# First modulation stage: latent shift and scale rows broadcast on chip through TensorE instead of a DRAM round trip

A Trainium2 kernel in raw Bass, reviewed for correctness before it was run.

## The reference

~~~python
import jax, jax.numpy as jnp
from jax import lax
import numpy as np
D_MODEL = 1024
BATCH = 1
SEQ = 1024
DEPTH = 2
GRID_W = 64
CTX_LEN = 256
N_EVEN = (DEPTH + 1) // 2
N_ODD = DEPTH // 2
MOD_CHUNKS = 6
EPS = 1e-6
CHUNK = 128
GMLP_GROUP_W = 128
D_GMLP = D_MODEL // 2
GMLP_GROUPS = D_GMLP // GMLP_GROUP_W
FOURIER_GROUP_W = 128
D_FOURIER = D_MODEL // 2
FOURIER_GROUPS = D_FOURIER // FOURIER_GROUP_W
EVEN_IN = 2 * D_GMLP + D_FOURIER
EVEN_MIX = D_GMLP + D_FOURIER
HEAD_DIM = 64
N_HEADS = (D_MODEL // 2) // HEAD_DIM
N_KV_HEADS = 2
Q_PER_KV = N_HEADS // N_KV_HEADS
WINDOW = 128
ATT_BLOCK = 128
AXIS_DIM = HEAD_DIM // 2
ROPE_BASE = 10000.0
D_CONV = D_MODEL // 2
CONV_WIDTH = 3
Q_W = N_HEADS * HEAD_DIM
KV_W = N_KV_HEADS * HEAD_DIM
ODD_SPLITS = (Q_W, Q_W + KV_W, Q_W + 2 * KV_W, Q_W + 2 * KV_W + D_CONV, Q_W + 2 * KV_W + 2 * D_CONV)
ODD_IN = Q_W + 2 * KV_W + 3 * D_CONV
ODD_MIX = Q_W + D_CONV
N_EXPERTS = 64
TOP_K = 6
D_EXPERT = 256
D_SHARED = 256
ROUTED_SCALE = 2.5
EXPERT_BLOCK = 128
kernel_name = "hybrid_gmlp_fourier_swa_conv_moe_dit"
def rms_norm(x, g):
    xf = x.astype(jnp.float32)
    y = xf * lax.rsqrt(jnp.mean(xf * xf, axis=-1, keepdims=True) + EPS)
    return (y * g.astype(jnp.float32)).astype(x.dtype)
def modulation(cond, w, b):
    m = jax.nn.silu(cond) @ w + b
    return jnp.split(m[..., None, :], MOD_CHUNKS, axis=-1)
def modulate(h, shift, scale):
    return h * (1 + scale) + shift
def axial_rope_tables(n_tok):
    rows = n_tok // GRID_W
    r = jnp.repeat(jnp.arange(rows, dtype=jnp.float32), GRID_W)
    col = jnp.tile(jnp.arange(GRID_W, dtype=jnp.float32), rows)
    inv = ROPE_BASE ** (-jnp.arange(0, AXIS_DIM, 2, dtype=jnp.float32) / AXIS_DIM)
    ang = jnp.stack([r[:, None] * inv, col[:, None] * inv], axis=1)
    return jnp.cos(ang), jnp.sin(ang)
def apply_axial_rope(x, cos, sin):
    b, s, h, _ = x.shape
    xr = x.reshape(b, s, h, 2, 2, AXIS_DIM // 2)
    x1, x2 = xr[..., 0, :], xr[..., 1, :]
    cs = cos[:, None].astype(x.dtype)
    sn = sin[:, None].astype(x.dtype)
    out = jnp.stack([x1 * cs - x2 * sn, x2 * cs + x1 * sn], axis=-2)
    return out.reshape(x.shape)
def heads(t, n):
    return t.reshape(t.shape[0], t.shape[1], n, HEAD_DIM)
def gmlp_spatial_gating(u, v, w_s, b_s):
    b, L, _ = u.shape
    nc = L // CHUNK
    u = jax.nn.gelu(u).reshape(b, nc, CHUNK, GMLP_GROUPS, GMLP_GROUP_W)
    vf = jax.nn.gelu(v).astype(jnp.float32).reshape(b, nc, CHUNK, GMLP_GROUPS, GMLP_GROUP_W)
    mu = jnp.mean(vf, axis=-1, keepdims=True)
    var = jnp.mean(jnp.square(vf - mu), axis=-1, keepdims=True)
    vn = ((vf - mu) * lax.rsqrt(var + 1e-5)).astype(u.dtype)
    f = jnp.einsum("gpq,bnqgc->bnpgc", w_s, vn) + b_s.T[:, :, None]
    return (u * f).reshape(b, L, D_GMLP)
def fourier_mix(f):
    b, L, _ = f.shape
    fg = f.astype(jnp.float32).reshape(b, L, FOURIER_GROUPS, FOURIER_GROUP_W)
    y = jnp.fft.fft2(fg, axes=(1, 3), norm="ortho").real
    return y.astype(f.dtype).reshape(b, L, D_FOURIER)
def even_mixer(h, w_in, w_s, b_s, w_out):
    u, v, f = jnp.split(h @ w_in, [D_GMLP, 2 * D_GMLP], axis=-1)
    mixed = jnp.concatenate([gmlp_spatial_gating(u, v, w_s, b_s), fourier_mix(f)], axis=-1)
    return mixed @ w_out
def short_conv(g_in, g_out, z_in, w):
    z = g_in * z_in
    L = z.shape[1]
    pad = CONV_WIDTH // 2
    zp = jnp.pad(z, ((0, 0), (pad, pad), (0, 0)))
    y = zp[:, 0:L] * w[0]
    for j in range(1, CONV_WIDTH):
        y = y + zp[:, j:j + L] * w[j]
    return g_out * y
def sink_softmax(parts, sink):
    m = sink
    for s in parts:
        m = jnp.maximum(m, jnp.max(s, axis=-1, keepdims=True))
    den = jnp.exp(sink - m)
    es = []
    for s in parts:
        e = jnp.exp(s - m)
        den = den + jnp.sum(e, axis=-1, keepdims=True)
        es.append(e)
    return [e / den for e in es]
def latent_window_attention(q, k, v, kc, vc, sink):
    b, s, _, dh = q.shape
    nb = s // ATT_BLOCK
    scale = dh ** -0.5
    qb = q.reshape(b, nb, ATT_BLOCK, N_KV_HEADS, Q_PER_KV, dh)
    def band(t):
        tb = t.reshape(b, nb, ATT_BLOCK, N_KV_HEADS, dh)
        tp = jnp.pad(tb, ((0, 0), (1, 1), (0, 0), (0, 0), (0, 0)))
        return jnp.concatenate([tp[:, :-2], tp[:, 1:-1], tp[:, 2:]], axis=2)
    kb, vb = band(k), band(v)
    s_band = jnp.einsum("bnqhgd,bnkhd->bnhgqk", qb, kb).astype(jnp.float32) * scale
    blk = jnp.arange(nb)[:, None, None]
    qpos = blk * ATT_BLOCK + jnp.arange(ATT_BLOCK)[None, :, None]
    kpos = (blk - 1) * ATT_BLOCK + jnp.arange(3 * ATT_BLOCK)[None, None, :]
    valid = (jnp.abs(kpos - qpos) <= WINDOW) & (kpos >= 0) & (kpos < s)
    s_band = jnp.where(valid[None, :, None, None], s_band, -jnp.inf)
    s_ctx = jnp.einsum("bnqhgd,bkhd->bnhgqk", qb, kc).astype(jnp.float32) * scale
    snk = sink.astype(jnp.float32).reshape(1, 1, N_KV_HEADS, Q_PER_KV, 1, 1)
    p_band, p_ctx = sink_softmax([s_band, s_ctx], snk)
    o = (jnp.einsum("bnhgqk,bnkhd->bnqhgd", p_band.astype(v.dtype), vb)
         + jnp.einsum("bnhgqk,bkhd->bnqhgd", p_ctx.astype(v.dtype), vc))
    return o.reshape(b, s, N_HEADS * dh)
def context_attention(qc, kc, vc, sink):
    b, lc, _, dh = qc.shape
    qg = qc.reshape(b, lc, N_KV_HEADS, Q_PER_KV, dh)
    sc = jnp.einsum("bqhgd,bkhd->bhgqk", qg, kc).astype(jnp.float32) * dh ** -0.5
    snk = sink.astype(jnp.float32).reshape(1, N_KV_HEADS, Q_PER_KV, 1, 1)
    (p,) = sink_softmax([sc], snk)
    o = jnp.einsum("bhgqk,bkhd->bqhgd", p.astype(vc.dtype), vc)
    return o.reshape(b, lc, N_HEADS * dh)
def odd_mixer(h, hc, w_in, q_g, k_g, sink, conv_w, w_out, cos, sin, ctx_out):
    q, k, v, g_in, g_out, z = jnp.split(h @ w_in, list(ODD_SPLITS), axis=-1)
    q = apply_axial_rope(rms_norm(heads(q, N_HEADS), q_g), cos, sin)
    k = apply_axial_rope(rms_norm(heads(k, N_KV_HEADS), k_g), cos, sin)
    v = heads(v, N_KV_HEADS)
    if ctx_out:
        qc, kc, vc, gc_in, gc_out, zc = jnp.split(hc @ w_in, list(ODD_SPLITS), axis=-1)
    else:
        kc, vc = jnp.split(hc @ w_in[:, Q_W:Q_W + 2 * KV_W], 2, axis=-1)
    kc = rms_norm(heads(kc, N_KV_HEADS), k_g)
    vc = heads(vc, N_KV_HEADS)
    y = jnp.concatenate([latent_window_attention(q, k, v, kc, vc, sink),
                         short_conv(g_in, g_out, z, conv_w)], axis=-1) @ w_out
    if not ctx_out:
        return y, None
    qc = rms_norm(heads(qc, N_HEADS), q_g)
    yc = jnp.concatenate([context_attention(qc, kc, vc, sink),
                          short_conv(gc_in, gc_out, zc, conv_w)], axis=-1) @ w_out
    return y, yc
def swiglu(x, w1, w3, w2):
    return (jax.nn.silu(x @ w1) * (x @ w3)) @ w2
def routed_experts(xf, idx, gates, w1, w3, w2):
    n, d = xf.shape
    nk = n * TOP_K
    flat_e = idx.reshape(-1)
    flat_g = gates.reshape(-1)
    flat_tok = jnp.arange(nk, dtype=jnp.int32) // TOP_K
    order = jnp.argsort(flat_e)
    sorted_e = flat_e[order]
    counts = jax.ops.segment_sum(jnp.ones((nk,), jnp.int32), flat_e, num_segments=N_EXPERTS)
    padded = (counts + EXPERT_BLOCK - 1) // EXPERT_BLOCK * EXPERT_BLOCK
    pend = jnp.cumsum(padded)
    pstart = pend - padded
    start = jnp.cumsum(counts) - counts
    dest = pstart[sorted_e] + jnp.arange(nk, dtype=jnp.int32) - start[sorted_e]
    n_blocks = (nk + N_EXPERTS * (EXPERT_BLOCK - 1) + EXPERT_BLOCK - 1) // EXPERT_BLOCK
    p_rows = n_blocks * EXPERT_BLOCK
    row_tok = jnp.full((p_rows,), n, jnp.int32).at[dest].set(flat_tok[order])
    row_gate = jnp.zeros((p_rows,), xf.dtype).at[dest].set(flat_g[order])
    block_start = jnp.arange(n_blocks, dtype=jnp.int32) * EXPERT_BLOCK
    block_e = jnp.minimum(jnp.searchsorted(pend, block_start, side="right"), N_EXPERTS - 1)
    x_pad = jnp.concatenate([xf, jnp.zeros((1, d), xf.dtype)], axis=0)
    def block_fn(args):
        tok, e, g = args
        xb = x_pad[tok]
        return swiglu(xb, w1[e], w3[e], w2[e]) * g[:, None]
    yb = lax.map(block_fn, (row_tok.reshape(n_blocks, EXPERT_BLOCK), block_e,
                            row_gate.reshape(n_blocks, EXPERT_BLOCK)))
    y = jax.ops.segment_sum(yb.reshape(p_rows, d), row_tok, num_segments=n + 1)
    return y[:n]
def moe(xf, router_w, router_b, w1, w3, w2, sw1, sw3, sw2):
    scores = jax.nn.sigmoid((xf @ router_w).astype(jnp.float32))
    _, idx = lax.top_k(scores + router_b.astype(jnp.float32), TOP_K)
    g = jnp.take_along_axis(scores, idx, axis=-1)
    g = g / (jnp.sum(g, axis=-1, keepdims=True) + 1e-20) * ROUTED_SCALE
    return routed_experts(xf, idx, g.astype(xf.dtype), w1, w3, w2) + swiglu(xf, sw1, sw3, sw2)
def setup_inputs(seed: int = 0) -> dict:
    key = jax.random.key(seed)
    k = jax.random.split(key, 26)
    d = D_MODEL
    def nrm(kk, shape, scale):
        return jax.random.normal(kk, shape, jnp.float32) * scale
    return {
        "x": nrm(k[0], (BATCH, SEQ, d), 1.0),
        "c": nrm(k[1], (BATCH, d), 1.0),
        "ctx": nrm(k[2], (BATCH, CTX_LEN, d), 1.0),
        "c_ctx": nrm(k[3], (d,), 1.0),
        "ada_w": nrm(k[4], (DEPTH, d, MOD_CHUNKS * d), 0.01),
        "ada_b": nrm(k[5], (DEPTH, MOD_CHUNKS * d), 0.02),
        "norm1_g": 1.0 + nrm(k[6], (DEPTH, d), 0.02),
        "norm2_g": 1.0 + nrm(k[7], (DEPTH, d), 0.02),
        "ev_w_in": nrm(k[8], (N_EVEN, d, EVEN_IN), d ** -0.5),
        "ev_w_s": nrm(k[9], (N_EVEN, GMLP_GROUPS, CHUNK, CHUNK), CHUNK ** -0.5),
        "ev_b_s": 1.0 + nrm(k[10], (N_EVEN, GMLP_GROUPS, CHUNK), 0.02),
        "ev_w_out": nrm(k[11], (N_EVEN, EVEN_MIX, d), EVEN_MIX ** -0.5),
        "od_w_in": nrm(k[12], (N_ODD, d, ODD_IN), d ** -0.5),
        "od_q_norm_g": 1.0 + nrm(k[13], (N_ODD, HEAD_DIM), 0.02),
        "od_k_norm_g": 1.0 + nrm(k[14], (N_ODD, HEAD_DIM), 0.02),
        "od_sink": nrm(k[15], (N_ODD, N_HEADS), 0.5),
        "od_conv_w": nrm(k[16], (N_ODD, CONV_WIDTH, D_CONV), CONV_WIDTH ** -0.5),
        "od_w_out": nrm(k[17], (N_ODD, ODD_MIX, d), ODD_MIX ** -0.5),
        "router_w": nrm(k[18], (DEPTH, d, N_EXPERTS), d ** -0.5),
        "router_b": nrm(k[19], (DEPTH, N_EXPERTS), 0.01),
        "exp_w_gate": nrm(k[20], (DEPTH, N_EXPERTS, d, D_EXPERT), d ** -0.5),
        "exp_w_up": nrm(k[21], (DEPTH, N_EXPERTS, d, D_EXPERT), d ** -0.5),
        "exp_w_down": nrm(k[22], (DEPTH, N_EXPERTS, D_EXPERT, d), D_EXPERT ** -0.5),
        "sh_w_gate": nrm(k[23], (DEPTH, d, D_SHARED), d ** -0.5),
        "sh_w_up": nrm(k[24], (DEPTH, d, D_SHARED), d ** -0.5),
        "sh_w_down": nrm(k[25], (DEPTH, D_SHARED, d), D_SHARED ** -0.5),
    }
def reference(x, c, ctx, c_ctx, ada_w, ada_b, norm1_g, norm2_g,
              ev_w_in, ev_w_s, ev_b_s, ev_w_out,
              od_w_in, od_q_norm_g, od_k_norm_g, od_sink, od_conv_w, od_w_out,
              router_w, router_b, exp_w_gate, exp_w_up, exp_w_down,
              sh_w_gate, sh_w_up, sh_w_down):
    b, s, d = x.shape
    lc = ctx.shape[1]
    cos, sin = axial_rope_tables(s)
    xc = ctx
    for l in range(DEPTH):
        last = l == DEPTH - 1
        even = l % 2 == 0
        need_ctx_mix = not (last and even)
        sh1, sc1, gt1, sh2, sc2, gt2 = modulation(c, ada_w[l], ada_b[l])
        h = modulate(rms_norm(x, norm1_g[l]), sh1, sc1)
        if need_ctx_mix:
            csh1, csc1, cgt1, csh2, csc2, cgt2 = modulation(c_ctx, ada_w[l], ada_b[l])
            hc = modulate(rms_norm(xc, norm1_g[l]), csh1, csc1)
        if even:
            e = l // 2
            y = even_mixer(h, ev_w_in[e], ev_w_s[e], ev_b_s[e], ev_w_out[e])
            yc = None if last else even_mixer(hc, ev_w_in[e], ev_w_s[e], ev_b_s[e], ev_w_out[e])
        else:
            o = l // 2
            y, yc = odd_mixer(h, hc, od_w_in[o], od_q_norm_g[o], od_k_norm_g[o], od_sink[o],
                              od_conv_w[o], od_w_out[o], cos, sin, not last)
        x = x + gt1 * y
        h2 = modulate(rms_norm(x, norm2_g[l]), sh2, sc2)
        moe_args = (router_w[l], router_b[l], exp_w_gate[l], exp_w_up[l], exp_w_down[l],
                    sh_w_gate[l], sh_w_up[l], sh_w_down[l])
        if last:
            x = x + gt2 * moe(h2.reshape(b * s, d), *moe_args).reshape(b, s, d)
        else:
            xc = xc + cgt1 * yc
            h2c = modulate(rms_norm(xc, norm2_g[l]), csh2, csc2)
            tokens = jnp.concatenate([h2.reshape(b * s, d), h2c.reshape(b * lc, d)], axis=0)
            out = moe(tokens, *moe_args)
            x = x + gt2 * out[:b * s].reshape(b, s, d)
            xc = xc + cgt2 * out[b * s:].reshape(b, lc, d)
    return x
_drawn_inputs = setup_inputs
def setup_inputs(seed=0):
    import zlib
    import numpy as np
    out = dict(_drawn_inputs(seed))
    spreads = {}
    factors = {'ctx': 4.28,
     'c_ctx': 2.861,
     'norm1_g': 3.633,
     'ev_b_s': 5.468,
     'od_q_norm_g': 49.982,
     'od_k_norm_g': 48.606,
     'od_sink': 8.0,
     'norm2_g': 3.302}
    for name, (base, spread) in spreads.items():
        noise = np.random.default_rng([zlib.crc32(name.encode()), seed]).standard_normal(out[name].shape)
        drawn = base * np.exp(spread * noise) if base else spread * noise
        out[name] = __import__('jax').numpy.asarray(drawn.astype(out[name].dtype))
    for name, factor in factors.items():
        out[name] = (out[name] * factor).astype(out[name].dtype)
    return out
~~~

## The kernel before

This version passed the check below.

Parts that the change does not touch are left out, as marked.

~~~python
from contextlib import ExitStack
import numpy as np
import concourse.bass as bass
from concourse import mybir
F32, BF16, I32, U32 = mybir.dt.float32, mybir.dt.bfloat16, mybir.dt.int32, mybir.dt.uint32
ALU = mybir.AluOpType
ACT = mybir.ActivationFunctionType
AX = mybir.AxisListType
ds = bass.ds
P = 128
D = 1024
KT = D // P
SEQ, CTX = 1024, 256
LT, CT = SEQ // P, CTX // P
NT = LT + CT
TOK = SEQ + CTX
EPS = 1e-6
HALF = D // 2
EVEN_IN = 3 * HALF
HEADS, KVH, DH = 8, 2, 64
QW, KVW = HEADS * DH, KVH * DH
ODD_IN = QW + 2 * KVW + 3 * HALF
ROPE = DH // 4
NE, TOPK, DE = 64, 6, 256
SCALE_ROUTED = 2.5
MOD = 6 * D
BANK = 512
KEYS = 3 * P + CTX
MASKED = -1e30
# ... lines 30 to 32 left out
UNIT = P // 2
HALF_Y = TOK
NBLK = blocks_bound(TOK)
TABLE = NBLK + 4
DUMMY = 4 * TOK
SLOT = 2 * KT * DE + 2 * D
RING = 5
W_COLS = 20480
SHARED_AT = (0, 2 * SLOT)
FIRST_SLOT = (1, 3)
EARLY = 4
DOWN_LAG = 2
class Machine:
    def __init__(self, nc, ctx, io):
        self.nc, self.ctx, self.io, self.sems = nc, ctx, io, {}
        def sb(name, shape, dt=F32):
            return ctx.enter_context(nc.sbuf_tensor(name, shape, dt))
# ... lines 50 to 72 left out
        self.ps = ctx.enter_context(nc.psum_tensor("ps", [P, 8 * BANK], F32))
        def dram(name, shape, dt=F32):
            return nc.dram_tensor(name, shape, dt).ap()
# ... lines 76 to 82 left out
    def sem(self, name):
        if name not in self.sems:
            self.sems[name] = self.ctx.enter_context(self.nc.semaphore(name))
# ... lines 86 to 102 left out
class Choice:
# ... lines 104 to 109 left out
    def score(self, t):
        return self.slab[:, 3, t, 0:NE]
    def biased(self, t):
        return self.slab[:, 3, t, NE:2 * NE]
    def mask(self, t):
# ... lines 115 to 154 left out
class Stage:
    def __init__(self, m):
        self.m, self.nc = m, m.nc
        self.mine = []
    def signals(self, stage, names):
        return [self.own(f"{stage}_{name}") for name in names.split()]
    def own(self, name):
# ... lines 162 to 168 left out
        pass
    def dve(self, dve):
        pass
    def pe(self, pe):
        pass
class Setup(Stage):
    def __init__(self, m):
        super().__init__(m)
        self.made, self.loaded = self.signals("setup", "made loaded")
    def sync(self, sp):
        m, io = self.m, self.m.io
        sp.dma_start(m.st[:, 0:KT], io["c"].rearrange("o (p k) -> (o p) k", k=KT)).then_inc(self.loaded, 16)
        sp.dma_start(m.st[:, KT:2 * KT], io["c_ctx"].rearrange("(p k) -> p k", k=KT)).then_inc(self.loaded, 16)
    def act(self, act):
        m = self.m
        act.wait_ge(self.loaded, 32)
        act.wait_ge(self.made, 1)
        self.nc.scalar.activation(m.cond[:, :, 0:2].rearrange("p k c -> p c k"),
                                  m.st[:, 0:2 * KT].rearrange("p (c k) -> p c k", c=2), ACT.Silu)
    def pool(self, pool):
        m, nc = self.m, self.nc
        g = nc.gpsimd
        g.memset(m.cond[:, :, :], 0.0).then_inc(self.made, 1)
        g.memset(m.ident[:, :], 0.0)
        g.memset(m.ones[:, :], 1.0)
        g.memset(m.before[:, :], 1.0)
        g.memset(m.band[:, :], 0.0)
        g.iota(m.iota_e[:, :], [[1, NE]], base=0, channel_multiplier=0, allow_small_or_imprecise_dtypes=True)
        g.iota(m.iota_unit[:, :], [[UNIT, 2]], base=0, channel_multiplier=P, allow_small_or_imprecise_dtypes=True)
        g.iota(m.iota_rank[:, :], [[1, 2]], base=0, channel_multiplier=1, allow_small_or_imprecise_dtypes=True)
        pool.drain()
        g.affine_select(out=m.ident[:, :], in_=m.ident[:, :], compare_op=ALU.not_equal, fill=1.0, base=0,
                        pattern=[[-1, P]], channel_multiplier=1)
        g.affine_select(out=m.before[:, :], in_=m.before[:, :], compare_op=ALU.is_gt, fill=0.0, base=0,
                        pattern=[[1, P]], channel_multiplier=-1)
        g.affine_select(out=m.band[:, 0:P], in_=m.band[:, 0:P], compare_op=ALU.is_ge, fill=MASKED, base=0,
                        pattern=[[1, P]], channel_multiplier=-1)
        g.affine_select(out=m.band[:, 2 * P:], in_=m.band[:, 2 * P:], compare_op=ALU.is_ge, fill=MASKED, base=0,
                        pattern=[[-1, P]], channel_multiplier=1)
class Modulation(Stage):
    PAIRS = KT // 2
    COLS = 4 * BANK
    BIAS_AT, GAIN_AT, ROW_AT = 6 * KT * P, 6 * KT * P + BANK, 6 * KT * P + 2 * BANK
    def __init__(self, m, layer, norm):
        super().__init__(m)
        self.product, self.rows, self.biased, self.ready, self.stored = self.signals("mod", "product rows biased ready stored")
        self.layer, self.norm = layer, norm
        self.pair = [self.own(f"weights_part{i}") for i in range(self.PAIRS)]
    def chunk(self, k):
        home, i = (self.m.ht, k) if k < 5 else (self.m.mx, k - 5)
        return home[:, i * self.COLS:(i + 1) * self.COLS]
    def bank_row(self, at):
        return self.m.mx[:, at:at + BANK]
    def sync(self, sp):
        m, io, L = self.m, self.m.io, self.layer
        w = io["ada_w"][L].rearrange("(p k) n -> p k n", k=KT)
        for k in range(KT):
            sp.dma_start(self.chunk(k), w[:, k, 0:self.COLS]).then_inc(self.pair[k // 2], 16)
        for s in range(4):
            part = slice(32 * s, 32 * s + 32)
            sp.dma_start(self.bank_row(self.BIAS_AT)[part, :], bcast(io["ada_b"][L, s * BANK:(s + 1) * BANK], 32)).then_inc(self.rows, 16)
            sp.dma_start(self.bank_row(self.GAIN_AT)[part, :],
                         bcast(io["norm1_g"][L, (s % 2) * BANK:(s % 2 + 1) * BANK], 32)).then_inc(self.rows, 16)
        for t in range(2):
            self.norm.load_tile(sp, t)
        self.norm.load_weights(sp)
    def act(self, act):
        m, L = self.m, self.layer
        act.wait_ge(self.ready, 1)
        for s in range(4):
            act.dma_start(m.modrow[L, :, s * BANK:(s + 1) * BANK],
                          self.bank_row(self.ROW_AT)[32 * s:32 * s + 2, :]).then_inc(self.stored, 16)
        act.wait_ge(self.stored, 64)
    def pe(self, pe):
        m, te = self.m, self.nc.tensor
        for k in range(KT):
            pe.wait_ge(self.pair[k // 2], 32)
            for s in range(4):
                last = te.matmul(m.ps[32 * s:32 * s + 32, 0:BANK], m.cond[:, k, :],
                                 self.chunk(k)[:, s * BANK:(s + 1) * BANK], start=(k == 0), stop=(k == KT - 1))
        last.then_inc(self.product, 1)
    def dve(self, dve):
        m, v = self.m, self.nc.vector
        row = self.bank_row(self.ROW_AT)
        dve.wait_ge(self.rows, 128)
        dve.wait_ge(self.product, 1)
        v.tensor_tensor(row, m.bank(0), self.bank_row(self.BIAS_AT), ALU.add).then_inc(self.biased, 1)
        dve.wait_ge(self.biased, 1)
        half = slice(2 * 32, 4 * 32)
        v.scalar_tensor_tensor(row[half, :], row[half, :], 1.0, self.bank_row(self.GAIN_AT)[half, :],
                               ALU.add, ALU.mult).then_inc(self.ready, 1)
class NormIn(Stage):
    SIDE_STEPS = 2
    def __init__(self, m, layer):
        super().__init__(m)
        chunks = [m.mx[:, at:at + 4 * BANK] for at in (0, 4 * BANK, 15 * BANK)]
        self.side = SideModulation(m, self.own, 0, 1, chunks, m.w[:, 34 * BANK:35 * BANK], 6) if layer == 0 else None
        self.mods, self.x_new, self.squared, self.varied, self.rooted = self.signals("norm", "mods x_new squared varied rooted")
        self.hready, self.transposed, self.hta, self.htd = self.signals("norm", "hready transposed hta htd")
        self.rows, self.rows_out, self.mods_ctx = self.signals("in", "rows rows_out mods_ctx")
        self.layer = layer
        self.xl = [self.own(f"tile_move{i}") for i in range(2)]
        self.xs = [self.own(f"tile_move{2 + i}") for i in range(2)]
        self.wl = self.own(f"in_w")
        if layer == 0:
            self.win, self.cols, self.tiles = EVEN_IN, [(HALF, HALF)], range(NT)
        else:
            self.win, self.cols, self.tiles = ODD_IN, [(0, QW), (QW, 2 * KVW)], range(NT)
    def weights(self):
        return self.m.w[:, 0:KT * self.win].rearrange("p (k n) -> p k n", k=KT)
    def parts(self, t):
        return self.cols if self.layer == 0 or t < LT else self.cols[1:]
    def row_out(self, t, i):
        m = self.m
        if self.layer == 0:
            return m.w[:, KT * EVEN_IN + t * HALF:KT * EVEN_IN + (t + 1) * HALF]
        if i == 0:
            return m.mx[:, t * QW:(t + 1) * QW]
        return m.kv[:, t * 2 * KVW:(t + 1) * 2 * KVW]
    def load_tile(self, sp, t):
        m, io, L = self.m, self.m.io, self.layer
        tok = slice(t * P, (t + 1) * P)
        if L:
            src = m.xres[tok, :]
            sp.dma_start(self.yin(t), m.y[0][tok, :]).then_inc(self.xl[t % 2], 16)
            sp.dma_start(self.yin2(t), m.y[0][HALF_Y + t * P:HALF_Y + (t + 1) * P, :]).then_inc(self.xl[t % 2], 16)
        else:
            src = io["x"][0, tok, :] if t < LT else io["ctx"][0, t * P - SEQ:(t + 1) * P - SEQ, :]
        sp.dma_start(m.st[:, (t % 2) * D:(t % 2 + 1) * D], src).then_inc(self.xl[t % 2], 16)
    def load_rows(self, eng, row, done):
        m, L = self.m, self.layer
        if L:
            eng.dma_start(m.gt[:, row * D:(row + 1) * D], bcast(m.modrow[0, row, 5 * D:6 * D])).then_inc(done, 16)
        for i, seg in enumerate((1, 0)):
            eng.dma_start(m.bc[:, (2 * row + i) * D:(2 * row + i + 1) * D],
                          bcast(m.modrow[L, row, seg * D:(seg + 1) * D])).then_inc(done, 16)
    def load_weights(self, sp):
        win = self.m.io["ev_w_in"][0].rearrange("(p k) n -> p k n", k=KT)
        sp.dma_start(self.weights(), win).then_inc(self.wl, 16)
    def pool(self, pool):
        if self.side:
            self.side.pool(pool)
    def hrow(self, t):
        o = (4 + t % 2) * TOK
        return self.m.mx[:, o:o + D]
    def sync(self, sp):
        m, io, L = self.m, self.m.io, self.layer
        for t in self.tiles:
            if t >= 2:
                sp.wait_ge(self.hready, t - 1)
                if L:
                    sp.wait_ge(self.xs[t % 2], 16 * (t // 2))
            if L or t >= 2:
                self.load_tile(sp, t)
            if t == 1:
                self.load_rows(sp, 1, self.mods_ctx)
            if L and t >= 1:
                self.store_x(sp, t - 1)
        if L:
            self.store_x(sp, NT - 1)
            for i in range(2):
                sp.wait_ge(self.xs[i], 16 * NT // 2)
    SHARES = range(KT * ODD_IN // SLOT)
    def fetch_share(self, sp, i):
        win = self.m.io["od_w_in"][0].rearrange("(p k) n -> p (k n)", k=KT)
        part = slice(i * SLOT, (i + 1) * SLOT)
        sp.dma_start(self.m.w[:, part], win[:, part]).then_inc(self.wl, 16)
    def store_x(self, sp, t):
        m = self.m
        sp.wait_ge(self.x_new, t + 1)
        sp.dma_start(m.xres[t * P:(t + 1) * P, :],
                     m.st[:, (t % 2) * D:(t % 2 + 1) * D]).then_inc(self.xs[t % 2], 16)
    def yin2(self, t):
        o = KT * ODD_IN + (t % 2) * D
        return self.m.w[:, o:o + D]
    def yin(self, t):
        o = (6 + t % 2) * TOK
        return self.m.mx[:, o:o + D]
    def act(self, act):
        m, a = self.m, self.nc.scalar
        self.load_rows(act, 0, self.mods)
        for t in range(NT + 2):
            if t < NT:
                x = m.st[:, (t % 2) * D:(t % 2 + 1) * D]
                if self.layer:
                    act.wait_ge(self.x_new, t + 1)
                else:
                    act.wait_ge(self.xl[t % 2], 16 * (t // 2 + 1))
                act.drain()
                a.activation(m.mx[:, LT * QW:LT * QW + D], x, ACT.Square, accum_out=m.ss[:, t:t + 1]).then_inc(self.squared, 1)
                act.wait_ge(self.varied, t + 1)
                a.activation(m.rstd[:, t:t + 1], m.rstd[:, t:t + 1], ACT.Sqrt).then_inc(self.rooted, 1)
            if 1 <= t <= NT:
                u = t - 1
                act.wait_ge(self.transposed, u + 1)
                a.copy(self.ht_part(u, 0), m.bank(2 * (u % 2)).rearrange("p (k n) -> p k n", k=4)).then_inc(self.hta, 1)
            if t >= 2:
                u = t - 2
                act.wait_ge(self.rows, u + 1)
                for i in range(2 - len(self.parts(u)), 2):
                    part = self.cols[i] if len(self.cols) == 2 else self.cols[0]
                    b = self.row_bank(u, i)
                    last = a.copy(self.row_out(u, i), m.bank(b, part[1]))
                last.then_inc(self.rows_out, 1)
    def row_bank(self, t, i):
        return 4 + 2 * (t % 2) + i
    def ht_part(self, t, half):
        m = self.m
        return m.ht[:, half * 4 * TOK:(half + 1) * 4 * TOK].rearrange("p (k n) -> p k n", k=4)[:, :, t * P:(t + 1) * P]
    def dve(self, dve):
        m, v = self.m, self.nc.vector
        dve.wait_ge(self.mods, 16 * (3 if self.layer else 2))
        for t in range(NT + 1):
            if self.side:
                for q in range(1, 3):
                    if self.SIDE_STEPS * (t - 2) == KT * q:
                        self.side.take(dve, q)
            if t == LT:
                dve.wait_ge(self.mods_ctx, 16 * (3 if self.layer else 2))
            if t < NT:
                x = m.st[:, (t % 2) * D:(t % 2 + 1) * D]
                c = 0 if t < LT else 1
                if self.layer:
                    dve.wait_ge(self.xl[t % 2], 48 * (t // 2 + 1))
                    v.tensor_tensor(self.yin(t), self.yin(t), self.yin2(t), ALU.add)
                    dve.drain()
                    v.tensor_tensor(self.yin(t), self.yin(t), m.gt[:, c * D:(c + 1) * D], ALU.mult)
                    dve.drain()
                    v.tensor_tensor(x, x, self.yin(t), ALU.add).then_inc(self.x_new, 1)
                dve.wait_ge(self.squared, t + 1)
                v.tensor_scalar(m.rstd[:, t:t + 1], m.ss[:, t:t + 1], 1.0 / D, EPS, ALU.mult, ALU.add).then_inc(self.varied, 1)
                dve.wait_ge(self.rooted, t + 1)
                v.reciprocal(m.rstd[:, t:t + 1], m.rstd[:, t:t + 1])
                if t >= 2:
                    dve.wait_ge(self.transposed, t - 1)
                dve.drain()
                v.scalar_tensor_tensor(self.hrow(t), x, m.rstd[:, t:t + 1], m.bc[:, 2 * c * D:(2 * c + 1) * D],
                                       ALU.mult, ALU.mult)
                dve.drain()
                v.tensor_tensor(self.hrow(t), self.hrow(t), m.bc[:, (2 * c + 1) * D:(2 * c + 2) * D],
                                ALU.add).then_inc(self.hready, 1)
            if t >= 1:
                u = t - 1
                dve.wait_ge(self.transposed, u + 1)
                v.tensor_copy(self.ht_part(u, 1), m.bank(2 * (u % 2) + 1).rearrange("p (k n) -> p k n", k=4)).then_inc(self.htd, 1)
    def pe(self, pe):
        m, te = self.m, self.nc.tensor
        for t in range(NT + 1):
            if self.side:
                for i in range(self.SIDE_STEPS * max(t - 1, 0), min(self.SIDE_STEPS * t, self.side.steps)):
                    self.side.step(pe, i)
            if t < NT:
                pe.wait_ge(self.hready, t + 1)
                if t >= 2:
                    pe.wait_ge(self.hta, t - 1)
                    pe.wait_ge(self.htd, t - 1)
                transpose_rows(te, m, self.hrow(t), 2 * (t % 2)).then_inc(self.transposed, 1)
            if t >= 1:
# ... lines 427 to 433 left out
                for i in range(2 - len(self.parts(u)), 2):
                    c0, n = self.cols[i] if len(self.cols) == 2 else self.cols[0]
                    for k in range(KT):
                        last = te.matmul(m.bank(self.row_bank(u, i), n), m.ht[:, k * TOK + u * P:k * TOK + (u + 1) * P],
                                         self.weights()[:, k, c0:c0 + n], start=(k == 0), stop=(k == KT - 1))
                last.then_inc(self.rows, 1)
def transpose_rows(te, m, rows, bank):
    by_slab = rows.rearrange("p (c k) -> p k c", k=KT)
    for k in range(KT):
        last = te.transpose(m.ps[:, bank * BANK + k * P:bank * BANK + (k + 1) * P], by_slab[:, k, :], m.ident[:, :])
    return last
TOKEN_CHUNKS = [(0, 512), (512, 512), (1024, 256)]
class EvenProjections(Stage):
# ... lines 447 to 471 left out
    def pe(self, pe):
# ... lines 473 to 478 left out
        for q, (col, _, c0, n) in enumerate(self.chunks()):
            if q >= 6:
                pe.wait_ge(self.done, q - 5)
            for k in range(KT):
                last = te.matmul(m.bank(q % 6, n), w[:, k, col:col + P], m.ht[:, k * TOK + c0:k * TOK + c0 + n],
                                 start=(k == 0), stop=(k == KT - 1))
            last.then_inc(self.product, 1)
        pe.wait_ge(self.vn, 1)
        pe.wait_ge(self.wst_sb, 1)
# ... lines 488 to 495 left out
    def act(self, act):
        m, a = self.m, self.nc.scalar
        a.activation(self.v_rows(), self.v_rows(), ACT.Gelu_apprx_tanh).then_inc(self.gelu_v, 1)
        for q, (_, slab, c0, n) in enumerate(self.chunks()):
            if q == 12:
                act.wait_ge(self.stats, 1)
                a.activation(m.bc[:, 1024:1024 + 4 * NT], m.bc[:, 1024:1024 + 4 * NT], ACT.Sqrt).then_inc(self.std, 1)
            act.wait_ge(self.product, q + 1)
            dst = m.mx[:, slab * TOK + c0:slab * TOK + c0 + n]
            if slab < 4:
# ... lines 506 to 509 left out
    def dve(self, dve):
        m, v = self.m, self.nc.vector
        G = 4 * NT
        dve.wait_ge(self.wst, 1)
        v.tensor_copy(m.bc[:, 512:1024], m.bank(7)).then_inc(self.wst_sb, 1)
        std, stats, mean = m.bc[:, 1024:1024 + G], m.bc[:, 1088:1088 + 6 * G], m.bc[:, 1408:1408 + 2 * G]
        dve.wait_ge(self.gelu_v, 1)
# ... lines 517 to 540 left out
class Fourier(Stage):
    H = SEQ // 2
# ... lines 543 to 599 left out
    def act(self, act):
        m, a = self.m, self.nc.scalar
        for t in range(NT):
            act.wait_ge(self.channel, t + 1)
            a.copy(self.spectrum(t)[:, 0:512], m.bank(2 * (t % 2))).then_inc(self.spread_a, 1)
        for g in range(4):
            act.wait_ge(self.sine, g + 1)
            if g >= 2:
                act.wait_ge(self.folded, g - 1)
            a.copy(m.st[:, (g % 2) * 512:(g % 2 + 1) * 512], m.bank(3 * (g % 2) + 1)).then_inc(self.sin_sb, 1)
        for g in range(4):
            act.wait_ge(self.ctx_sum, g + 1)
            a.copy(m.mx[:, (4 + g) * TOK + SEQ:(5 + g) * TOK], m.bank(6 + g % 2, CTX)).then_inc(self.ctx_out, 1)
    def dve(self, dve):
        m, v, H = self.m, self.nc.vector, self.H
# ... lines 615 to 625 left out
class SideModulation:
    RING = 3
    ROW_AT = NT * NE
# ... lines 629 to 641 left out
    def pool(self, pool):
# ... lines 643 to 645 left out
        for i in range(self.steps):
            q, k = self.first + i // KT, i % KT
            if i >= self.RING:
                pool.wait_ge(self.product, i - self.RING + 1)
            g.dma_start(self.wchunk(i), w[:, k, q * 4 * BANK:(q + 1) * 4 * BANK]).then_inc(self.chunk[i % self.RING], 16)
            if i == 0:
                for s in range(4):
                    part = slice(32 * s, 32 * s + 32)
                    g.dma_start(self.row()[part, :].rearrange("p (q n) -> p q n", q=3), bcast(bias[s], 32)).then_inc(self.rows, 16)
                    of = io["norm2_g" if s < 2 else "norm1_g"][L, (s % 2) * BANK:(s % 2 + 1) * BANK]
                    g.dma_start(self.gain()[part, :], bcast(of, 32)).then_inc(self.rows, 16)
        pool.wait_ge(self.ready, 1)
        out = m.modrow[L].rearrange("r (q g n) -> g r q n", q=3, g=4)
        for s in range(4):
            g.dma_start(out[s][:, self.first:3], self.row()[32 * s:32 * s + 2, self.first * BANK:].rearrange(
                "p (q n) -> p q n", n=BANK)).then_inc(self.stored, 16)
        pool.wait_ge(self.stored, 64)
    def steps_in(self, t):
        q, part = divmod(t, 3)
        return range(KT * q + 3 * part, KT * q + min(3 * part + 3, KT)) if q < 3 else range(0)
    def step(self, pe, i):
# ... lines 667 to 671 left out
        for s in range(4):
            last = te.matmul(m.bank(self.bank)[32 * s:32 * s + 32, :], m.cond[:, k, :],
                             self.wchunk(i)[:, s * BANK:(s + 1) * BANK], start=(k == 0), stop=(k == KT - 1))
        last.then_inc(self.product, 1)
    def take(self, dve, q):
        m, v = self.m, self.nc.vector
        done = q - self.first + 1
        if done == 1:
            dve.wait_ge(self.rows, 128)
        dve.wait_ge(self.product, KT * done)
        part = self.row()[:, q * BANK:(q + 1) * BANK]
        v.tensor_tensor(part, m.bank(self.bank), part, ALU.add).then_inc(self.evacuated, 1)
# ... lines 684 to 688 left out
        if q == 2:
            last.then_inc(self.ready, 1)
class MixOut(Stage):
    def __init__(self, m, layer, tiles):
# ... lines 693 to 708 left out
    W_OUT = (19 * BANK, 0)
    W_HROW = (13 * BANK, 17 * BANK)
    W_Y = 36 * BANK
# ... lines 712 to 737 left out
    def sync(self, sp):
        m, io, L = self.m, self.m.io, self.layer
        for i, (row, seg) in enumerate(((0, 4), (0, 3), (1, 4), (1, 3))):
            sp.dma_start(m.bc[:, i * D:(i + 1) * D],
                         bcast(m.modrow[L, row, seg * D:(seg + 1) * D])).then_inc(self.mods, 16)
        for row in range(2):
            sp.dma_start(m.gt[:, row * D:(row + 1) * D],
                         bcast(m.modrow[L, row, 2 * D:3 * D])).then_inc(self.mods, 16)
        sp.dma_start(m.choice.small(m.choice.BIAS, NE), bcast(io["router_b"][L])).then_inc(self.mods, 16)
        n = self.tiles
        for t in range(n + 1):
# ... lines 749 to 765 left out
            if t == (n - 1 if self.side else n // 2):
                if self.side:
                    sp.wait_ge(self.side.product, self.side.steps)
                self.prefetch_shared(sp)
        for i in range(2):
            sp.wait_ge(self.xs[i], 8 * n)
            sp.wait_ge(self.hs[i], 8 * n)
    def act(self, act):
        m, a = self.m, self.nc.scalar
        n = self.tiles
        for t in range(n + 2):
# ... lines 777 to 783 left out
            if 1 <= t <= n:
                u = t - 1
                act.wait_ge(self.transposed, u + 1)
                a.copy(self.ht_part(u, 0), m.bank(4).rearrange("p (k n) -> p k n", k=4)).then_inc(self.hta, 1)
            if t >= 2:
                u = t - 2
# ... lines 790 to 794 left out
    def dve(self, dve):
        m, v = self.m, self.nc.vector
        n = self.tiles
        dve.wait_ge(self.mods, 112)
        for t in range(n + 1):
            if t >= 3:
# ... lines 801 to 806 left out
            if t < n:
                c = 0 if t < LT else 1
                dve.wait_ge(self.product, t + 1)
                b = 2 * (t % 2) * BANK
                v.tensor_tensor(self.ytmp(t), m.ps[:, b:b + D], m.gt[:, c * D:(c + 1) * D], ALU.mult).then_inc(self.gated_y, 1)
                dve.wait_ge(self.xl[t % 2], 16 * (t // 2 + 1))
                dve.drain()
# ... lines 814 to 833 left out
    def pe(self, pe):
# ... lines 835 to 839 left out
        for t in range(n + 2):
            if t < n:
                if t >= 2:
                    pe.wait_ge(self.gated_y, t - 1)
                for h in range(2):
                    for k in range(KT):
                        last = te.matmul(m.bank(2 * (t % 2) + h), m.mx[:, k * TOK + t * P:k * TOK + (t + 1) * P],
                                         wout[:, k, h * BANK:(h + 1) * BANK], start=(k == 0), stop=(k == KT - 1))
                last.then_inc(self.product, 1)
                if self.side:
                    for i in self.side.steps_in(t):
# ... lines 851 to 868 left out
class OddProjections(Stage):
    ROPE_AT = KT * ODD_IN
    GAIN_AT = ROPE_AT + 2 * LT * 2 * ROPE
    STD_AT = GAIN_AT + 2 * DH
    NSTD = LT * HEADS + NT * KVH
    CONV_AT = STD_AT + NSTD
    QTMP_AT = 20480 - 2 * QW
# ... lines 876 to 879 left out
    def sync(self, sp):
# ... lines 881 to 885 left out
        for j in range(3):
            sp.dma_start(m.w[:, self.CONV_AT + 4 * j:self.CONV_AT + 4 * j + 4],
                         io["od_conv_w"][0, j, :].rearrange("(m c) -> c m", c=P),
                         allow_slow_non_contiguous=True).then_inc(self.tables, 16)
    def products(self):
        base = QW + 2 * KVW
# ... lines 892 to 897 left out
    def pe(self, pe):
# ... lines 899 to 901 left out
        for n, (_, _, col, half) in enumerate(self.products()):
# ... lines 903 to 905 left out
            for k in range(KT):
                last = te.matmul(m.bank(n % 8), w[:, k, col:col + P],
                                 m.ht[:, k * TOK + half * BANK:k * TOK + (half + 1) * BANK],
                                 start=(k == 0), stop=(k == KT - 1))
            last.then_inc(self.product, 1)
    def act(self, act):
        m, a = self.m, self.nc.scalar
# ... lines 913 to 915 left out
        for i in range(4):
            for half in range(2):
                n = 6 * i + half
                act.wait_ge(self.product, n + 1)
                if i:
                    act.wait_ge(self.z_out, 2 * i)
                a.copy(m.st[:, half * BANK:(half + 1) * BANK], m.bank(n % 8)).then_inc(self.gin_out, 1)
    def dve(self, dve):
        m, v = self.m, self.nc.vector
# ... lines 925 to 988 left out
    def conv(self, dve, i, zc, yc, gin):
        m, v = self.m, self.nc.vector
        w = m.w[:, self.CONV_AT:self.CONV_AT + 12]
        for half in range(2):
            n = 6 * i + 2 + half
            dve.wait_ge(self.gin_out, 2 * i + half + 1)
            dve.wait_ge(self.product, n + 1)
            if half == 0:
                dve.drain()
# ... lines 998 to 1005 left out
        for half in range(2):
            n = 6 * i + 4 + half
            dve.wait_ge(self.product, n + 1)
            c = slice(half * BANK, (half + 1) * BANK)
            v.tensor_tensor(m.mx[:, (4 + i) * TOK + half * BANK:(4 + i) * TOK + (half + 1) * BANK], yc[:, c],
                            m.bank(n % 8), ALU.mult).then_inc(self.out_done, 1)
class Attention(Stage):
    UNITS = LT * HEADS // KVH
    QPK = HEADS // KVH
    KT_AT = 0
    QT_AT = NT * P
    S_AT = QT_AT + QPK * SEQ
    R_AT = S_AT + 3 * 2 * KEYS
    ONES_AT = R_AT + QPK * P
    SMALL_AT = ONES_AT + DH
    SINK_AT = SMALL_AT + 4 * 10
    PT_AT = 8704
# ... lines 1023 to 1082 left out
    def pe(self, pe):
# ... lines 1084 to 1109 left out
        def p_v(t):
# ... lines 1111 to 1117 left out
            for c, u in enumerate(keys):
                for h in range(KVH):
                    last = te.matmul(m.bank(6)[h * DH:(h + 1) * DH, :], m.kv[:, u * 2 * KVW + KVW + h * DH:u * 2 * KVW + KVW + (h + 1) * DH],
                                     self.pt(t)[:, h, c].rearrange("p j n -> p (j n)"), start=(c == 0), stop=(c == len(keys) - 1))
            last.then_inc(self.product, 1)
        def spread(t):
            pe.wait_ge(self.diag_made, 4 * t + 4)
            pe.wait_ge(self.q_sb, min(t + 2, LT))
# ... lines 1126 to 1159 left out
    def buffer_free(self, eng, i):
        if i >= 3:
            eng.wait_ge(self.turned, self.upto[i - 3])
    def take_group(self, copy, i, g):
        t, j = divmod(i, 4)
        part = self.groups[i][g][1]
# ... lines 1166 to 1169 left out
    def act(self, act):
        m, a = self.m, self.nc.scalar
        def q_out(t):
            act.wait_ge(self.q_t, t + 1)
            a.copy(self.qt(t), m.bank(7).rearrange("p (j n) -> p j n", j=self.QPK)).then_inc(self.q_sb, 1)
        def r_out(t):
            act.wait_ge(self.r_made, t + 1)
            if t:
                act.wait_ge(self.o_out, t)
            a.copy(self.r_rows(), m.bank(7)).then_inc(self.r_sb, 1)
        act.wait_ge(self.kt_made, 1)
        a.copy(m.ht[:, self.KT_AT:self.KT_AT + 2 * BANK], m.ps[:, 0:2 * BANK]).then_inc(self.keys_sb, 1)
        q_out(0)
        for s in range(self.UNITS + 2):
            t, j = divmod(s, 4)
            if s < self.UNITS:
# ... lines 1186 to 1188 left out
                a.mul(self.scores_of(s)[:, :, n:n + CTX],
                      m.ps[:, 2 * BANK:4 * BANK].rearrange("p (h c) -> p h c", h=2)[:, :, 0:CTX], DH ** -0.5).then_inc(self.ctx_out, 1)
            if s >= 2:
                i = s - 2
                for g in range(2):
                    act.wait_ge(self.turned, (self.upto[i - 1] if i else 0) + g + 1)
                    if i // 4 >= 2:
                        act.wait_ge(self.product, i // 4 - 1)
                    self.take_group(a.copy, i, g).then_inc(self.pt_a, 1)
            if 1 <= s <= self.UNITS:
                i = s - 1
# ... lines 1200 to 1210 left out
    def dve(self, dve):
# ... lines 1212 to 1218 left out
        def o_out(t):
            dve.wait_ge(self.product, t + 1)
            dve.wait_ge(self.r_sb, t + 1)
            v.tensor_tensor(m.mx[:, 0:4 * TOK].rearrange("p (j n) -> p j n", j=4)[:, :, t * P:(t + 1) * P],
                            m.bank(6).rearrange("p (j n) -> p j n", j=4),
                            self.r_rows().rearrange("p (j n) -> p j n", j=4), ALU.mult).then_inc(self.o_out, 1)
        for s in range(self.UNITS + 2):
# ... lines 1226 to 1244 left out
            if s >= 2:
                i = s - 2
                if len(self.groups[i]) == 3:
                    dve.wait_ge(self.turned, self.upto[i])
                    if i // 4 >= 2:
                        dve.wait_ge(self.product, i // 4 - 1)
                    self.take_group(v.tensor_copy, i, 2).then_inc(self.pt_d, 1)
            if 1 <= s <= self.UNITS:
# ... lines 1253 to 1261 left out
class Route(Stage):
    GK, DK, CNT, PAD, PEND, PSTART, EB, ENT = (
        284, 354, 414, 478, 542, 606, 670, 680)
    ONES = 800
    JUNK = 864
    DROW, DBLK = 930, 990
    FILLED, INCL, LE, UNITS, UNITS_I, LASTRANK = 1056, 1120, 1184, 1440, 1444, 1448
    ON_POOL = 1
# ... lines 1270 to 1368 left out
    def act(self, act):
        m, a, n = self.m, self.nc.scalar, self.n
        def h_out(t):
            act.wait_ge(self.h_t, t + 1)
            if t:
                act.wait_ge(self.down, t)
            a.copy(m.st[:, D + 768:D + 1024], m.bank(2, 256)).then_inc(self.ht_sb, 1)
        def y_out(t):
            act.wait_ge(self.down, t + 1)
            if t >= 2:
                act.wait_ge(self.ys[t % 2], 16 * (t // 2))
            y = m.bc[:, 3 * D:4 * D] if t % 2 else m.st[:, 0:D]
            a.copy(y, m.ps[:, 3 * BANK:5 * BANK]).then_inc(self.y_sb, 1)
            act.wait_ge(self.y_sb, t + 1)
            act.dma_start(m.y[self.layer][t * P:(t + 1) * P, :], y).then_inc(self.ys[t % 2], 16)
        for t in range(n):
# ... lines 1385 to 1389 left out
            a.activation(m.st[:, D:D + 256], m.bank(t % 2)[:, 0:256], ACT.Silu).then_inc(self.silu_done, 1)
            a.copy(m.st[:, D + 256:D + 512], m.bank(t % 2)[:, 256:512]).then_inc(self.silu_done, 1)
            if t:
                y_out(t - 1)
# ... lines 1394 to 1398 left out
    def dve(self, dve):
        m, v, n = self.m, self.nc.vector, self.n
        N = n * TOPK
# ... lines 1402 to 1502 left out
class Experts(Stage):
# ... lines 1504 to 1552 left out
    def sync(self, sp):
# ... lines 1554 to 1591 left out
        for slot in range(RING):
            loads = (NE - slot + RING - 1) // RING
            sp.wait_ge(self.w_gu[slot], 32 * loads + 1)
            sp.wait_ge(self.w_down[slot], 16 * loads + 1)
    def rows(self, parity):
        return self.m.bc[:, parity * D:(parity + 1) * D]
    def rows_t(self, parity):
# ... lines 1599 to 1686 left out
    def hold(self, act, b, parity):
# ... lines 1688 to 1692 left out
        for k in range(2):
            a.copy(held[:, k], ring[:, k]).then_inc(self.held_gu, 1)
    def act(self, act):
        m, a = self.m, self.nc.scalar
        def h_out(b):
            act.wait_ge(self.h_t, b + 1)
            act.wait_ge(self.down, b + 1)
            a.copy(m.st[:, D + 512:D + 768], m.bank(3, 256)).then_inc(self.ht_sb, 1)
        def hold_down(b):
            rank = self.rank(act, 1, b)
            self.loaded(act, rank, self.w_down, 16)
            act.wait_ge(self.down, b + 1)
            a.copy(self.held_down(), m.arena[:, ds(self.at(rank) + 2 * KT * DE, 2 * D)]).then_inc(self.held_d, 1)
        def body(b, parity, first):
            if not first:
# ... lines 1708 to 1716 left out
    def turn_rows(self, dve, b, parity):
        dve.wait_ge(self.xl[parity], 32 * (b - parity) + 64)
        self.nc.vector.transpose(self.rows_t(parity).rearrange("p (k c j) -> p c k j", k=KT, c=4),
                                 self.rows(parity).rearrange("p (c i k) -> p c k i", c=4, k=KT)).then_inc(self.x_t, 1)
    def next_index(self, b, parity):
        m = self.m
# ... lines 1723 to 1741 left out
    def dve(self, dve):
        m, v = self.m, self.nc.vector
        def y_out(b, tile, last=False):
            dve.wait_ge(self.down, b + 2)
            if not last:
                dve.wait_ge(self.y_free, b + 1)
            v.tensor_scalar(self.y_tile(tile), m.ps[:, 4 * BANK:6 * BANK], self.gate(b), None, ALU.mult).then_inc(self.y_d, 1)
        self.next_index(2, 0)
        def body(b, parity, first):
# ... lines 1751 to 1762 left out
class Output(Stage):
# ... lines 1764 to 1769 left out
    SHARES = (2, 3)
    X_AT = 2 * SLOT
    X_TILES = {2: range(0, SLOT // D), 3: range(SLOT // D, LT)}
# ... lines 1773 to 1786 left out
    def sync(self, sp):
        m, out = self.m, self.m.io["out"]
        sp.dma_start(self.gate(), bcast(m.modrow[1, 0, 5 * D:6 * D])).then_inc(self.gl, 16)
        for t in range(LT):
            sp.dma_start(self.y(t), m.y[1][t * P:(t + 1) * P, :]).then_inc(self.yl[t], 16)
# ... lines 1792 to 1882 left out
INPUTS = ["x", "c", "ctx", "c_ctx", "ada_w", "ada_b", "norm1_g", "norm2_g", "ev_w_in", "ev_w_s", "ev_b_s", "ev_w_out",
          "od_w_in", "od_q_norm_g", "od_k_norm_g", "od_sink", "od_conv_w", "od_w_out", "router_w", "router_b",
          "exp_w_gate", "exp_w_up", "exp_w_down", "sh_w_gate", "sh_w_up", "sh_w_down"]
def kernel(**inputs):
# ... lines 1887 to 1891 left out
    io = {name: nc.dram_tensor(name, a.shape, mybir.dt.from_np(a.dtype), kind="ExternalInput").ap()
          for name, a in arrays.items()}
    io["out"] = nc.dram_tensor("out", (1, SEQ, D), F32, kind="ExternalOutput").ap()
# ... lines 1895 to 1897 left out
~~~

## The change

The change removes the DRAM round trip for the latent token row of layer 0's first modulation chunk. Once the row tile is ready, four matmuls with a broadcast identity column copy partition `32*s` to all 128 partitions. ScalarE and VectorE then evacuate scale and shift straight into `m.bc`. Only the context row still goes to `modrow`. Its stores count on the norm stage's `mods` semaphore, and the sync engine waits for them just before loading that row, so the stores overlap the start of the norm stage.

~~~diff
--- before.py
+++ after.py
@@ -210,9 +210,9 @@
     COLS = 4 * BANK
     BIAS_AT, GAIN_AT, ROW_AT = 6 * KT * P, 6 * KT * P + BANK, 6 * KT * P + 2 * BANK
     def __init__(self, m, layer, norm):
         super().__init__(m)
-        self.product, self.rows, self.biased, self.ready, self.stored = self.signals("mod", "product rows biased ready stored")
+        self.product, self.rows, self.biased, self.ready, self.spread = self.signals("mod", "product rows biased ready spread")
         self.layer, self.norm = layer, norm
         self.pair = [self.own(f"weights_part{i}") for i in range(self.PAIRS)]
     def chunk(self, k):
         home, i = (self.m.ht, k) if k < 5 else (self.m.mx, k - 5)
@@ -235,19 +235,26 @@
     def act(self, act):
         m, L = self.m, self.layer
         act.wait_ge(self.ready, 1)
         for s in range(4):
-            act.dma_start(m.modrow[L, :, s * BANK:(s + 1) * BANK],
-                          self.bank_row(self.ROW_AT)[32 * s:32 * s + 2, :]).then_inc(self.stored, 16)
-        act.wait_ge(self.stored, 64)
+            act.dma_start(m.modrow[L, 1:2, s * BANK:(s + 1) * BANK],
+                          self.bank_row(self.ROW_AT)[32 * s + 1:32 * s + 2, :]).then_inc(self.norm.mods, 16)
+        act.wait_ge(self.spread, 1)
+        self.nc.scalar.copy(m.bc[:, 0:D], m.ps[:, 3 * BANK:5 * BANK])
     def pe(self, pe):
         m, te = self.m, self.nc.tensor
         for k in range(KT):
             pe.wait_ge(self.pair[k // 2], 32)
             for s in range(4):
                 last = te.matmul(m.ps[32 * s:32 * s + 32, 0:BANK], m.cond[:, k, :],
                                  self.chunk(k)[:, s * BANK:(s + 1) * BANK], start=(k == 0), stop=(k == KT - 1))
         last.then_inc(self.product, 1)
+        pe.wait_ge(self.ready, 1)
+        for pair in ((2, 3), (0, 1)):
+            for s in pair:
+                last = te.matmul(m.bank(1 + s), m.ident[:, 32 * s:32 * s + 1].broadcast_to([P, P]),
+                                 self.bank_row(self.ROW_AT), start=True, stop=True)
+            last.then_inc(self.spread, 1)
     def dve(self, dve):
         m, v = self.m, self.nc.vector
         row = self.bank_row(self.ROW_AT)
         dve.wait_ge(self.rows, 128)
@@ -256,8 +263,10 @@
         dve.wait_ge(self.biased, 1)
         half = slice(2 * 32, 4 * 32)
         v.scalar_tensor_tensor(row[half, :], row[half, :], 1.0, self.bank_row(self.GAIN_AT)[half, :],
                                ALU.add, ALU.mult).then_inc(self.ready, 1)
+        dve.wait_ge(self.spread, 2)
+        v.tensor_copy(m.bc[:, D:2 * D], m.ps[:, BANK:3 * BANK])
 class NormIn(Stage):
     SIDE_STEPS = 2
     def __init__(self, m, layer):
         super().__init__(m)
@@ -320,8 +329,10 @@
                     sp.wait_ge(self.xs[t % 2], 16 * (t // 2))
             if L or t >= 2:
                 self.load_tile(sp, t)
             if t == 1:
+                if L == 0:
+                    sp.wait_ge(self.mods, 64)
                 self.load_rows(sp, 1, self.mods_ctx)
             if L and t >= 1:
                 self.store_x(sp, t - 1)
         if L:
@@ -345,9 +356,10 @@
         o = (6 + t % 2) * TOK
         return self.m.mx[:, o:o + D]
     def act(self, act):
         m, a = self.m, self.nc.scalar
-        self.load_rows(act, 0, self.mods)
+        if self.layer:
+            self.load_rows(act, 0, self.mods)
         for t in range(NT + 2):
             if t < NT:
                 x = m.st[:, (t % 2) * D:(t % 2 + 1) * D]
                 if self.layer:
@@ -376,9 +388,10 @@
         m = self.m
         return m.ht[:, half * 4 * TOK:(half + 1) * 4 * TOK].rearrange("p (k n) -> p k n", k=4)[:, :, t * P:(t + 1) * P]
     def dve(self, dve):
         m, v = self.m, self.nc.vector
-        dve.wait_ge(self.mods, 16 * (3 if self.layer else 2))
+        if self.layer:
+            dve.wait_ge(self.mods, 48)
         for t in range(NT + 1):
             if self.side:
                 for q in range(1, 3):
                     if self.SIDE_STEPS * (t - 2) == KT * q:
~~~

## The check

The check is the build for the chip, then a run in the instruction-level simulator with its race detector on. The run must end, and the outputs must be finite and agree with the reference within bounds. The ways it can end:

A. it passes
B. a data race: two accesses to the same memory (SBUF, PSUM or DRAM) that nothing orders, a PSUM bank conflict among them
C. a semaphore race: a wait that different increments can meet, or an increment or clear that is not ordered with a wait and can change what the wait sees
D. deadlock or hang: instructions wait on each other for ever, whether the build finds the cycle, the simulator stops, or the run times out
E. NaN or inf turns up in an output or on the way
F. wrong values: finite, but they differ from the reference by more than the check allows
G. a read of memory that was never written or still holds another tile's data, or an access out of bounds
H. the build refuses the kernel: no space, an operand or instruction that the hardware rules do not allow, or a check of the builder such as low-precision accumulation
I. the chip stops the program with an error

## The review, before the run

**Broadcast arithmetic.** With `m.ident[:, 32 * s:32 * s + 1].broadcast_to([P, P])` as the stationary operand, every output partition receives `row[32*s, :]`.
- All 128 partitions of the row tile are written by the bias add, so no unwritten value meets a zero weight.
- Banks 3 and 4 (s = 2, 3) are scale and go to `bc[:, 0:D]`. Banks 1 and 2 are shift and go to `bc[:, D:2*D]`. This matches `for i, seg in enumerate((1, 0))` in `load_rows`.
- Each output is 512 fp32 in one bank with `start=True`. Values and shapes look right.

**PSUM.** ScalarE reads banks 3 and 4 after `spread` 1, while PE writes banks 1 and 2. VectorE reads those after `spread` 2. Bank 0 was consumed before `ready`. NormIn's first transposes wait on `hready`, which follows both copies. No bank conflict.

**`ident`.** It is written by the pool in Setup. Modulation's PE already reads `cond` with no wait of its own, so a barrier between stages must exist. Safe.

**`bc` readers.** VectorE drains before reading its own half. ScalarE's half precedes its Square and `squared`, which VectorE awaits. Safe.

**Semaphore counts.**
- `norm.mods` receives 4 × 16 = 64, and SP waits for 64 before `load_rows(sp, 1, ...)`. That orders the DRAM write and read of row 1.
- Incrementing a NormIn semaphore during Modulation has a precedent in `xl` and `wl`.
- Layer 1 waits for 48 from its own three loads. Layer 0 already left 32 on this name before the change, so a clear must lie between the layers.
- `spread` reaches 2 and is awaited at 1 and 2. No deadlock found.

**Dropped DRAM row.** No visible reader uses `modrow[0, 0, 0:2*D]` other than the removed layer 0 `load_rows(act, 0, ...)`.

**Source of the stores.** This deserves the least trust. The four ACT-queue DMAs read `self.bank_row(self.ROW_AT)[32 * s + 1:32 * s + 2, :]`.
- `ROW_AT` = 6·8·128 + 1024 = 7168, so they read `mx` columns 7168:7680 on partitions 1, 33, 65 and 97.
- The old code ended Modulation with `act.wait_ge(self.stored, 64)`, so those reads were complete before NormIn. That wait is gone.
- The only wait on the new count is SP's, at its trip t == 1.

NormIn reuses the region. `hrow(t)` starts at `(4 + t % 2) * TOK`. For t = 1 that is 5·1280 = 6400, ending at 7424. Columns 7168:7424 of all partitions overlap the bytes the DMAs read.

VectorE writes `hrow(1)` after these waits only:
- `squared` ≥ 2 and `rooted` ≥ 2, which come from ScalarE;
- ScalarE's own waits, which are `xl` (SP's prefetched tiles) and `varied`.

None of them depends on `mods`. VectorE's wait on `mods` is now under `if self.layer`, and its `mods_ctx` wait comes only at t == LT = 8. SP's wait on 64 reaches VectorE through tile 2's load at the earliest, which is one trip too late.

A stage barrier does not close the gap. Modulation deliberately leaves the `xl` and `wl` loads in flight across it, and other stages end with explicit DMA waits. The Trainium skill's DMA page says that the full completion increment is what shows a transfer has finished. Issuing from ACT and then draining ScalarE proves nothing about the reads.

In simulated time the 2 KiB stores very likely finish well before trip 1. Values would then come out right, but no chain of waits orders the read before the write. A happens-before detector should report `hrow(1)` against the `modrow` store.

**Other `mx` users.** `hrow(0)` (5120:6144), the Square output (4096:5120) and the side chunks (0:4096 and from 7680) miss the row. `yin` is for layer 1 only.

Chances: A 0.17, B 0.73, C 0.03, D 0.02, E 0.005, F 0.015, G 0.01, H 0.015, I 0.005.

Forecast: B

## The result

The version failed with a data race.

~~~text
RaceCondition: Single-core race (core 0)
WRITE(arena) without proper synchronization with prior op READ(arena) that updates norm_mods to 16, but this WRITE only waited on norm_mods >= 0. The prior op is SDMA packets on HWDGE queue of Activation (qActDynamicHW) engines 0 (#0 on engine 0).
Prior Instruction I-3681 : ACT DMACopy wait:S[mod_ready]>=1 out=[dt.float32@modrow_set+6144:[[512, 1], [1, 512]]] in=[dt.float32@arena_set+58368:[[30720, 1], [1, 512]]] queue=qActDynamicHW mode=Copy oob_is_err=True cce_op=AluOpType.bypass single_packet=False ant_dge_precooked=True  update:S[norm_mods]+=16
Current Instruction I-6029 : DVE TensorScalarPtr out=[dt.float32@arena_set+26880:[[30720, 128], [1, 1024]]] in=[dt.float32@st_set+1024:[[2048, 128], [1, 1024]], dt.float32@rstd_set+1:[[10, 128], [1, 1]], dt.float32@bc_set:[[4096, 128], [1, 1024]]] op0=AluOpType.mult reverse0=False op1=AluOpType.mult reverse1=False apply_transpose=False is_tensor_scalar_addr=False is_scalar_tensor_tensor=True is_tensor_tensor_scan=False negate_second_output=False 
~~~

## The repair

A later version passed the same check. Against the failing version:

~~~diff
--- before.py
+++ after.py
@@ -202,19 +202,19 @@
         g.affine_select(out=m.before[:, :], in_=m.before[:, :], compare_op=ALU.is_gt, fill=0.0, base=0,
                         pattern=[[1, P]], channel_multiplier=-1)
         g.affine_select(out=m.band[:, 0:P], in_=m.band[:, 0:P], compare_op=ALU.is_ge, fill=MASKED, base=0,
                         pattern=[[1, P]], channel_multiplier=-1)
         g.affine_select(out=m.band[:, 2 * P:], in_=m.band[:, 2 * P:], compare_op=ALU.is_ge, fill=MASKED, base=0,
                         pattern=[[-1, P]], channel_multiplier=1)
 class Modulation(Stage):
     PAIRS = KT // 2
     COLS = 4 * BANK
-    BIAS_AT, GAIN_AT, ROW_AT = 6 * KT * P, 6 * KT * P + BANK, 6 * KT * P + 2 * BANK
+    BIAS_AT, GAIN_AT, ROW_AT = 6 * KT * P, 6 * KT * P + BANK, 19 * BANK
     def __init__(self, m, layer, norm):
         super().__init__(m)
         self.product, self.rows, self.biased, self.ready, self.spread = self.signals("mod", "product rows biased ready spread")
         self.layer, self.norm = layer, norm
         self.pair = [self.own(f"weights_part{i}") for i in range(self.PAIRS)]
     def chunk(self, k):
         home, i = (self.m.ht, k) if k < 5 else (self.m.mx, k - 5)
         return home[:, i * self.COLS:(i + 1) * self.COLS]
     def bank_row(self, at):
~~~

## Why

**The lines.** The old `Modulation.act` ended with `act.wait_ge(self.stored, 64)`, so its stores from the row tile had finished before ScalarE left the stage. The change sends the stores' increments to `self.norm.mods` and drops that wait. The one new wait on that count is on the sync engine, in `NormIn.sync` at t == 1: `sp.wait_ge(self.mods, 64)`. In `NormIn.dve`, the wait on `mods` now sits under `if self.layer:`, so VectorE never waits for these stores directly in layer 0.

**The overlap.** `ROW_AT` was 6·8·128 + 1024 = 7168, so the row tile is `mx` columns 7168 to 7680. `hrow(t)` starts at `(4 + t % 2) * TOK`. For t = 1 it covers 6400 to 7424, so 256 columns of the row tile are overwritten.

The message agrees:
- The arena row is 30720 elements. The store's source, 58368, is 30720 + 27648, which is partition 1, arena column 27648.
- If `mx` begins at arena column 20480 (`W_COLS`), that is `mx` column 7168. The VectorE output at 26880 is then `mx` column 6400.
- The operands `rstd_set+1` and `st_set+1024` identify trip t = 1 of `NormIn.dve`.
- `modrow_set+6144` is row 1, column 0, so the prior op is the s = 0 store of the context row.

**The order of events.** After `ready`, ScalarE issues four stores, waits for `spread` and goes on into NormIn. VectorE's waits up to `hrow(1)` are `spread`, `squared`, `rooted` and the stage crossing. ScalarE behind them waits only on `xl` for prefetched tiles and on `varied`. None of these follows from `norm_mods`, so the checker reports that the write had waited on `norm_mods >= 0`.

Only the first use of that half is open. Tile 2's load stands after the wait on 64 in the sync engine's program, and `squared` for t = 2 needs that load. The write of `hrow(3)` is therefore ordered.

**The repair.** It changes one expression: `ROW_AT` becomes `19 * BANK`, columns 9728 to 10240. No wait is added. The stores may still be in flight during NormIn, but nothing shown there writes those columns in layer 0:
- `hrow` lies within 5120 to 7424.
- The Square output covers 4096 to 5120.
- The side chunks cover 0 to 4096 and 7680 to 9728, ending exactly where the row begins.
- `yin` reaches these columns only in layer 1.

Within Modulation, the weight chunks in `mx` end at 6144, and the bias and gain rows end at 7168.

Later writers of these columns, such as the g = 3 copy in `Fourier.act` (9984 to 10240), come after a chain. The sync engine waits for 64 and then loads the context rows, and VectorE waits for `mods_ctx` at t == LT. The repair thus removes the conflict by placement rather than hiding it.

The unchanged parts of the change (the broadcast matmuls, the copies into `m.bc` and the count of 64) are not the cause, since the later version passes with them.

**Not settled.** Only one offending pair is printed. The stores for s = 1, 2 and 3 follow the same pattern on partitions 33, 65 and 97, but no message shows them. Restoring a wait on 64 before VectorE's first write to `hrow(1)` should also order the pair; not run.

## On a chip

It could do harm: if a store is late, VectorE overwrites the first 256 of its 512 columns before they are read, and wrong context shift or scale values go to `modrow` without an error. The Trainium skill's DMA page supports this in saying that only the full completion increment shows the data has moved, and nothing else orders the two accesses. No chip run and no timing of the store against the write are shown, so how likely a bad outcome is stays open.

## The review in hindsight

The forecast was right, and for the pair that the tool printed. The deciding step was to ask what the dropped `act.wait_ge(self.stored, 64)` had protected besides the DRAM row, namely the source tile of the stores. The review put `ROW_AT` at 7168 to 7680 beside `hrow(1)` at 6400 to 7424, then listed the waits VectorE passes in NormIn before that write and found none that depends on `mods`.

Two further points held up. It said a stage boundary would not close the gap, and the run agrees. It also saw that the sync engine's wait reaches VectorE through tile 2's load at the earliest, which is why trip 1 is the exposed one. Its list of the other `mx` users, with side chunks at 0 to 4096 and from 7680, is part of the arithmetic behind the repaired address, though it does not give 9728 as the end of the last side chunk. No real flaw shows.

## What to carry to other kernels

When a change moves or removes a wait on a DMA store, check two things the old wait gave: the destination is ready for its reader, and the source may be overwritten. A wait on another engine covers the source only if the next writer's own chain of waits passes through it, so trace that chain for each reuse of the bytes, the first one above all. Comparing column ranges of every tile in the shared region helps to find the reuse. Moving the source to columns whose next writer is already ordered, by existing waits, after the store's completion lets the store overlap the next stage without a new wait.
